# A change to a kernel

A Trainium2 kernel in Tile. Each change is traced through the code before it is run; then its result is given, and at the end why.

## The inputs

From the reference program:

~~~python
D_MODEL = 1024
BATCH = 1
SEQ = 1024
DEPTH = 1
HEAD_DIM = 64
N_HEADS_DIL = 8
N_HEADS_SB = 8
D_DIL = N_HEADS_DIL * HEAD_DIM
D_SB = N_HEADS_SB * HEAD_DIM
D_MIX = D_DIL + D_SB
DILATION_PATTERNS = ((128, 1), (512, 4), (2048, 16))
SB_BLOCK = 128
N_GROUPS = 4
EXPERTS_PER_GROUP = 8
N_EXPERTS = N_GROUPS * EXPERTS_PER_GROUP
TOP_K = 2
D_FF_EXPERT = D_MODEL // 2
MOE_BLOCK = 128
NORM_EPS = 1e-6
kernel_name = "hymba_dilated_stickbreak_hmoe_block"
_drawn_inputs = setup_inputs
def setup_inputs(seed: int = 0) -> dict:
    key = jax.random.key(seed)
    ks = jax.random.split(key, 16)
    d = D_MODEL
    def nrm(k, shape, std):
        return jax.random.normal(k, shape, jnp.float32) * std
    return {
        "x": nrm(ks[0], (BATCH, SEQ, d), 1.0),
        "c": nrm(ks[1], (BATCH, d), 1.0),
        "w_ada": nrm(ks[2], (DEPTH, d, 6 * d), 0.5 * d ** -0.5),
        "b_ada": nrm(ks[3], (DEPTH, 6 * d), 0.02),
        "g_mix": 1.0 + nrm(ks[4], (DEPTH, d), 0.02),
        "w_in": nrm(ks[5], (DEPTH, d, 3 * D_MIX), d ** -0.5),
        "g_dil_out": 1.0 + nrm(ks[6], (DEPTH, D_DIL), 0.02),
        "g_sb_out": 1.0 + nrm(ks[7], (DEPTH, D_SB), 0.02),
        "w_out": nrm(ks[8], (DEPTH, D_MIX, d), D_MIX ** -0.5),
        "g_ffn": 1.0 + nrm(ks[9], (DEPTH, d), 0.02),
        "w_group": nrm(ks[10], (DEPTH, d, N_GROUPS), d ** -0.5),
        "w_expert": nrm(ks[11], (DEPTH, d, N_EXPERTS), d ** -0.5),
        "w_gate": nrm(ks[12], (DEPTH, N_EXPERTS, d, D_FF_EXPERT), d ** -0.5),
        "w_up": nrm(ks[13], (DEPTH, N_EXPERTS, d, D_FF_EXPERT), d ** -0.5),
        "w_down": nrm(ks[14], (DEPTH, N_EXPERTS, D_FF_EXPERT, d), D_FF_EXPERT ** -0.5),
        "g_final": 1.0 + nrm(ks[15], (d,), 0.02),
    }
def setup_inputs(seed=0):
    import zlib
    import numpy as np
    out = dict(_drawn_inputs(seed))
    spreads = {}
    factors = {'g_mix': 6.093, 'g_dil_out': 8.0, 'g_sb_out': 8.0, 'g_ffn': 6.319, 'g_final': 2.863}
    for name, (base, spread) in spreads.items():
        noise = np.random.default_rng([zlib.crc32(name.encode()), seed]).standard_normal(out[name].shape)
        drawn = base * np.exp(spread * noise) if base else spread * noise
        out[name] = __import__('jax').numpy.asarray(drawn.astype(out[name].dtype))
    for name, factor in factors.items():
        out[name] = (out[name] * factor).astype(out[name].dtype)
    return out
~~~

## The kernel

This version passes the check below. Parts that the changes do not touch are left out, as marked.

~~~python
import numpy as np
import concourse.bass as bass
import concourse.bacc as bacc
import concourse.tile as tile
from concourse import mybir
from concourse.bass_utils import run_bass_kernel_spmd
F32 = mybir.dt.float32
F32R = mybir.dt.float32r
BF16 = mybir.dt.bfloat16
I32 = mybir.dt.int32
U32 = mybir.dt.uint32
AF = mybir.ActivationFunctionType
ALU = mybir.AluOpType
AX = mybir.AxisListType
PSUM = bass.MemoryType.PSUM
DRAM = bass.MemoryType.DRAM
T = 1024
D = 1024
KT = 8
NE = 32
CAP = 96
EPS = 1e-6
NSLOT = 49
ROW = 1028
BIG = 1.0e30
L7 = 3
LAG = 2
OSP = 24
LDS = [10, 11, 12, 13, 14, 15, 18, 24, 30, 36, 36]
PACE = 3
VADD = 2
XA, TA, DA = 6, 4, 5
LLX = 36
SLX = 4
LT = 24
PLO = ()
class Units:
    def __init__(self, items=()):
        self.items = [i if isinstance(i, tuple) else (i, 1, None) for i in items]
        self.total = sum(i[1] for i in self.items)
        self.spent = 0
    def upto(self, frac):
        while self.items and self.spent + self.items[0][1] / 2 <= frac * self.total:
            fn, cost, ready = self.items[0]
            if ready is not None and not ready():
                return
            self.items.pop(0)
            self.spent += cost
            fn()
    def take(self, n):
        for _ in range(n):
            fn, cost, _ = self.items.pop(0)
            self.spent += cost
            fn()
    def rest(self):
        self.take(len(self.items))
def build(nc, tc, I, out, cap=CAP):
    from contextlib import ExitStack
    ctx = ExitStack()
    pool = lambda name, bufs, **kw: ctx.enter_context(tc.tile_pool(name=name, bufs=bufs, **kw))
    cp = pool("const", 1)
    up = pool("u", NSLOT)
    sp = pool("small", 2)
    pS = pool("psS", 2, space=PSUM)
    pB = pool("psB", 4, space=PSUM)
    dp = pool("dram", 1, space=DRAM)
    V, A, G, PE = nc.vector, nc.scalar, nc.gpsimd, nc.tensor
    GATE = [0]
    def load(dst, src):
        d = nc.sync.dma_start(dst, src)
        if not GATE[0]:
            return
        queue_after(d, act_now())
    def act_now():
        return next(i for i in reversed(nc.cur_bb.bb.instructions) if i.engine == mybir.EngineType.Activation)
    def queue_after(d, ins):
        tc.add_manual_dep(d.ins, ins.name, mybir.DependencyInfo(
            mybir.DependencyClass.Sync, mybir.DependencyReason.DATA), reason="order of transfers")
    def slot(name, dt=F32):
        return up.tile([128, ROW], dt, name=name, tag="u")[:, :1024]
    def bank(name, shape=(128, 512)):
        return pB.tile(list(shape), F32, name=name, tag="b")
    def wide(name):
        return pS.tile([128, 1024], F32, name=name, tag="S")
    def f32(ap):
        return ap.bitcast(F32)
    ident = cp.tile([128, 128], F32, name="ident")
    identb = cp.tile([128, 128], BF16, name="identb")
    negb = cp.tile([128, 128], BF16, name="negb")
    trib = cp.tile([128, 128], BF16, name="trib")
    onesb = cp.tile([128, 128], BF16, name="onesb")
    ones = cp.tile([128, 128], F32, name="ones")
    iot = cp.tile([128, NE], F32, name="iot")
    tid = cp.tile([128, KT], I32, name="tid")
    cols = cp.tile([128, 80], F32, name="cols")
    wr = cp.tile([128, KT, 36], F32, name="wr")
    eps = cp.tile([128, 1], F32, name="eps")
    nc.sync.dma_start(cols, I["cols"])
    nc.sync.dma_start(ident, I["ident"])
    G.memset(eps, EPS)
    G.memset(ones, 1.0)
    G.memset(onesb, 1.0)
    modc = cp.tile([128, 48], F32, name="modc")
    amix = cp.tile([128, KT], F32, name="amix")
    affn = cp.tile([128, KT], F32, name="affn")
    b_ada = cols[:, 0:48]
    g_mix, g_ffn = cols[:, 48:56], cols[:, 56:64]
    g_out = cols[:, 64:72]
    def rsqrt(dst, ss, n, scale):
        t = sp.tile([128, 4, n], F32, name="rs", tag="rs%d" % n)
        v, h, u, q = (t[:, i] for i in range(4))
        V.tensor_scalar(v, ss, scale, EPS, op0=ALU.mult, op1=ALU.add)
        V.tensor_scalar(q.bitcast(I32), v.bitcast(I32), -0.5, 1597463007.0, op0=ALU.mult, op1=ALU.add)
        V.tensor_scalar(h, v, -0.5, None, op0=ALU.mult)
        for i in range(3):
            if n == 1:
                V.scalar_tensor_tensor(u, q, h, q, op0=ALU.mult, op1=ALU.mult)
            else:
                V.tensor_mul(u, q, q)
                V.tensor_mul(u, u, h)
            V.scalar_tensor_tensor(dst if i == 2 else q, u, 1.5, q, op0=ALU.add, op1=ALU.mult)
    mod3 = modc.rearrange("p (v k) -> p v k", v=6)
    bad3 = b_ada.rearrange("p (v k) -> p v k", v=6)
# ... lines 124 to 126 left out
    for k in range(KT):
        t = slot(f"xT{k}")
        nc.sync.dma_start(t, I["xT"][k * 128:(k + 1) * 128, :])
        xT.append(t)
    sc = slot("sc")
    A.activation(sc, cb, AF.Silu)
    def ada(v, k):
        w = slot(f"wada{v}_{k}")
        r = v * 1024 + k * 128
        load(w, I["w_adaT"][r:r + 128, :])
        return w
    def ada_red(w, v, k):
        V.tensor_tensor_reduce(w, w, sc, op0=ALU.mult, op1=ALU.add, scale=1.0, scalar=0.0,
                               accum_out=modc[:, v * 8 + k:v * 8 + k + 1])
    def load_wqk(i):
        raw = slot(f"wqk{i}")
        load(raw, I["wqk"][i])
        return raw
    def load_wv(m, s):
        raw = slot(f"wv{m}_{s}")
        load(raw, I["wv"][m, :, s * 1024:(s + 1) * 1024])
        return raw
    wa, wraw = {}, {}
    for k in range(KT):
        wa[k] = (ada(1, k), ada(0, k))
        if k == 0:
            wraw[0], wraw[1], wraw[2] = load_wqk(0), load_wqk(1), load_wv(0, 0)
        elif k == 2:
            wraw[3] = load_wv(0, 1)
    sq = [slot("xsq0")] + [slot(f"xsq{k}") for k in range(1, KT)]
# ... lines 157 to 163 left out
    def mod_k(k):
        ada_red(wa[k][0], 1, k)
        ada_red(wa[k][1], 0, k)
        V.tensor_add(mod3[:, 0:2, k], mod3[:, 0:2, k], bad3[:, 0:2, k])
        V.scalar_tensor_tensor(amix[:, k:k + 1], modc[:, 8 + k:9 + k], 1.0, g_mix[:, k:k + 1],
                               op0=ALU.add, op1=ALU.mult)
    mod_k(0)
    rx = cp.tile([128, KT], F32, name="rx")
    rsqrt(rx, ssx, KT, 1.0 / D)
    Rps = wide("Rps")
    dgs = slot("dgs")
    for k in range(KT):
        dg = dgs[:, k * 128:(k + 1) * 128]
        V.tensor_scalar_mul(dg, ident, rx[:, k:k + 1])
        PE.matmul(Rps[:, k * 128:(k + 1) * 128], ones, dg, start=True, stop=True)
    wsp = {}
    for i in range(4):
        hi, lo = slot(f"w0_{i}h", F32R), slot(f"w0_{i}l", F32R)
        if i == 3:
            Rb = slot("Rb")
            A.activation(Rb, Rps, AF.Copy)
        A.activation(hi, wraw[i], AF.Copy)
        (G if i > 1 else V).tensor_sub(lo, wraw[i], f32(hi))
        wsp[i] = [w.rearrange("p (k c) -> p k c", k=KT if i < 2 else 4) for w in (hi, lo)]
    hh, hl = [], []
    pw = [wide("pj0"), wide("pj1")]
    pb = [bank(f"pj{i}") for i in range(4)]
    acc = dp.tile([T, D], F32, name="acc")
    rows = dp.tile([4, 1024], F32, name="rows")
    def ada_units():
        us = []
        st = {}
        def fetch(v, k):
            st[v, k] = ada(v, k)
        def red(v, k):
            ada_red(st[v, k], v, k)
        order = [(v, k) for v in (2, 4, 3, 5) for k in range(KT)]
        for i, (v, k) in enumerate(order):
            us.append(lambda v=v, k=k: (fetch(v, k), red(v, k)))
        def fin():
            V.tensor_add(modc[:, 16:48], modc[:, 16:48], b_ada[:, 16:48])
            V.scalar_tensor_tensor(affn, modc[:, 32:40], 1.0, g_ffn, op0=ALU.add, op1=ALU.mult)
            for i, src in enumerate((modc[:, 16:24], affn, modc[:, 24:32], modc[:, 40:48])):
                nc.sync.dma_start(rows[i].rearrange("(k p) -> p k", p=128), src)
        us.append(fin)
        return us
    def split(raw, name, hi=A, lo=V):
        h = slot(name + "h", F32R)
        l = slot(name + "l", F32R)
        (A.copy if hi is A else hi.tensor_copy)(h, raw)
        lo.tensor_sub(l, raw, f32(h))
        return h, l
    QK, evacs = {}, []
    def flush():
        for fn in evacs:
            fn()
        evacs.clear()
    def qk_alloc(p, which):
        if which == 0:
            QK[p] = dict(sa=slot(f"sa{p}", F32R), sb=slot(f"sb{p}", F32R))
        else:
            QK[p].update(ka=slot(f"ka{p}", F32R), kb=slot(f"kb{p}", F32R), kl=slot(f"kl{p}", F32R))
    def qk_evac(p, which, c, ps):
        t = QK[p]
        if which == 0:
            A.activation(t["sa"][0:64, c], ps[0:64], AF.Copy)
            A.activation(t["sb"][64:128, c], ps[64:128], AF.Copy)
            V.tensor_sub(t["sa"][64:128, c], ps[0:64], f32(t["sa"][0:64, c]))
            V.tensor_sub(t["sb"][0:64, c], ps[64:128], f32(t["sb"][64:128, c]))
        else:
            A.activation(t["ka"][0:64, c], ps[0:64], AF.Copy)
            A.activation(t["kb"][64:128, c], ps[64:128], AF.Copy)
            A.activation(t["ka"][64:128, c], ps[0:64], AF.Copy)
            A.activation(t["kb"][0:64, c], ps[64:128], AF.Copy)
            V.tensor_sub(t["kl"][0:64, c], ps[0:64], f32(t["ka"][0:64, c]))
            V.tensor_sub(t["kl"][64:128, c], ps[64:128], f32(t["kb"][64:128, c]))
    def qk_units(p):
        st = {}
        def fetch(which):
            st["raw", which] = load_wqk(2 * p + which)
        def prep(which):
            hi, lo = split(st.pop(("raw", which)), f"w{which}{p}")
            st[which] = (hi.rearrange("p (k c) -> p k c", k=KT), lo.rearrange("p (k c) -> p k c", k=KT))
        def mm(which, half, k0):
            if k0 == 0:
                if half == 0:
                    qk_alloc(p, which)
                st["ps"] = bank(f"pj{p}_{which}_{half}")
            ps = st["ps"]
            hi, lo = st[which]
            c = slice(half * 512, half * 512 + 512)
            for k in (k0, k0 + 1):
                PE.matmul(ps, hi[:, k, :], hh[k][:, c], start=(k == 0), stop=False)
                PE.matmul(ps, hi[:, k, :], hl[k][:, c], start=False, stop=False)
                PE.matmul(ps, lo[:, k, :], hh[k][:, c], start=False, stop=(k == KT - 1))
            if k0 == 6:
                evacs.append(lambda: qk_evac(p, which, c, ps))
        out = []
        for which in (0, 1):
            ms = [(lambda w=which, h=h, k=k0: mm(w, h, k)) for h in (0, 1) for k0 in (0, 2, 4, 6)]
            out.append((lambda w=which: fetch(w), lambda w=which: prep(w), ms))
        return out
    VV = {}
    def v_units(m):
        st = {}
        def fetch():
            for s in (0, 1):
                st["raw", s] = load_wv(m, s)
        def prep():
            for s in (0, 1):
                hi, lo = split(st.pop(("raw", s)), f"wv{m}_{s}", hi=V)
                st["h", s] = hi.rearrange("p (k c) -> p k c", k=4)
                st["l", s] = lo.rearrange("p (k c) -> p k c", k=4)
        def mm(tt, k0):
            if k0 == 0:
                if tt == 0:
                    VV[m] = [slot(f"v{m}_{s}").rearrange("p (t c) -> p t c", t=4) for s in (0, 1)]
                st["ps"] = bank(f"pv{m}_{tt}", (128, 256))
            ps = st["ps"]
            c = slice(tt * 128, tt * 128 + 128)
            for k in range(k0, k0 + 4):
                wh, wl = st["h", k // 4][:, k % 4], st["l", k // 4][:, k % 4]
                PE.matmul(ps, hh[k][:, c], wh, start=(k == 0), stop=False)
                PE.matmul(ps, hh[k][:, c], wl, start=False, stop=False)
                PE.matmul(ps, hl[k][:, c], wh, start=False, stop=(k == KT - 1))
            if k0 == 4:
                A.activation(VV[m][tt // 4][:, tt % 4], ps, AF.Copy)
        return [(fetch, prep, [(lambda t=tt, k=k0: mm(t, k)) for tt in range(KT) for k0 in (0, 4)])]
    oT_dram = dp.tile([4, 128, 4, 256], F32, name="oT_dram")
    osum = {}
    OT, OG, r_out, Bt = {}, {}, {}, {}
    ready = set()
    S, P, PT = {}, {}, {}
    def info(s):
        p, i = divmod(s, 16)
        if p == KT - 1:
            return p, 2 * (3 - i // 4) + i % 4 // 2, i % 2, False
        return p, i // 2, i % 2, p < 4
    def load_bias(p):
        for hd in (0, 1):
            Bt[p, hd] = slot(f"B{p}_{hd}")
            load(Bt[p, hd], I["bias"][2 * p + hd])
    def qk(s_):
        p, qb, hd, dil = info(s_)
        t = QK[p]
        L = T - 128 * qb
        s = wide(f"S{s_}")
        S[s_] = s
        q = slice(qb * 128, qb * 128 + 128)
        sq, kk = (t["sa"], t["ka"]) if hd == 0 else (t["sb"], t["kb"])
        r = slice(0, 64) if hd == 0 else slice(64, 128)
        for c0 in range(0, L, 512):
            n = min(512, L - c0)
            kc = slice(qb * 128 + c0, qb * 128 + c0 + n)
            o = s[:, c0:c0 + n]
            last = dil or c0 > 0
            PE.matmul(o, sq[:, q], kk[:, kc], start=True, stop=False)
            PE.matmul(o, sq[r, q], t["kl"][r, kc], start=False, stop=last)
            if not last:
                PE.matmul(s[:, 0:128], identb, negb, start=False, stop=True)
    def soft_a(s_):
        p, qb, hd, dil = info(s_)
        L = T - 128 * qb
        s = S.pop(s_)[:, :L]
        e = slot(f"P{s_}")
        P[s_] = [e]
        if dil:
            e = e[:, :L]
            st = sp.tile([128, 4], F32, name=f"st{s_}", tag="st", bufs=4)
            V.tensor_tensor_reduce(e, s, Bt[p, hd][:, :L], op0=ALU.add, op1=ALU.min, scale=-0.125,
                                   scalar=BIG, accum_out=st[:, 0:1])
            A.activation(e, e, AF.Exp, bias=st[:, 0:1], scale=-1.0, accum_out=st[:, 2:3])
            P[s_].append(st)
        else:
            k = slot(f"K{s_}")
            A.activation(k[:, :L], s, AF.Sigmoid, scale=-0.125)
            A.activation(e[:, :L], s, AF.Sigmoid, scale=0.125)
            P[s_].append(k)
    def soft_b(s_):
        p, qb, hd, dil = info(s_)
        L = T - 128 * qb
        b, k = P[s_]
        if dil:
            V.reciprocal(k[:, 3:4], k[:, 2:3])
            V.tensor_scalar_mul(b[:, :L], b[:, :L], k[:, 3:4])
        else:
            V.tensor_tensor_scan(k[:, :L], k[:, :L], k[:, :L], 1.0, op0=ALU.mult, op1=ALU.bypass)
            V.tensor_mul(b[:, 1:L], b[:, 1:L], k[:, 0:L - 1])
    def trans(s_):
        p, qb, hd, dil = info(s_)
        g, qo = qb // 2, qb % 2
        nj = KT - 2 * g
        if qo == 0:
            PT[p, g, hd] = [slot(f"PT{s_}_{x}").rearrange("p (j q) -> p j q", j=4)
                            for x in range((nj + 3) // 4)]
        e = P.pop(s_)[0]
        for x in range((nj + 3) // 4):
            j0, j1 = max(4 * x, qo), min(4 * x + 4, nj)
            if j1 <= j0:
                continue
            tp = bank(f"tp{s_}_{x}").rearrange("p (j q) -> p j q", j=4)
            for jl in range(j0, j1):
                PE.transpose(tp[:, jl - 4 * x, :], e[:, (jl - qo) * 128:(jl - qo) * 128 + 128], ident)
            dst = PT[p, g, hd][x][:, j0 - 4 * x:j1 - 4 * x, qo * 128:qo * 128 + 128]
            if dil or (s_ + x) % 4 == 0:
                A.activation(dst, tp[:, j0 - 4 * x:j1 - 4 * x, :], AF.Copy)
            else:
                V.tensor_copy(dst, tp[:, j0 - 4 * x:j1 - 4 * x, :])
    def pv(p, g):
        nj = KT - 2 * g
        ps = bank(f"o{p}_{g}", (128, 256))
        if p >= 4:
            if p == 4:
                OG[g] = slot(f"og{g}").rearrange("p (i q) -> p i q", i=4)
            dst = OG[g][:, p - 4]
        else:
            if g == 0:
                OT[p] = slot(f"oT{p}").rearrange("p (g q) -> p g q", g=4)
            dst = OT[p][:, g]
        order = list(range(1, nj)) + [0]
        pt = [PT.pop((p, g, hd)) for hd in (0, 1)]
        for n, jl in enumerate(order):
            j = 2 * g + jl
            w = 256 if jl else 128
            for hd in (0, 1):
                c = (p % 2) * 128 + hd * 64
                PE.matmul(ps[hd * 64:hd * 64 + 64, 0:w], VV[p // 2][j // 4][:, j % 4, c:c + 64],
                          pt[hd][jl // 4][:, jl % 4, 0:w],
                          start=(n == 0), stop=(n == nj - 1))
        A.activation(dst, ps, AF.Copy)
        squares(p, g, dst)
        if p == 7:
            split_o(1, g, OG.pop(g), slice(3, 4))()
        elif p < 4 and g == 3:
            nc.sync.dma_start(oT_dram.rearrange("g r i q -> r i g q")[:, p], OT.pop(p))
    def squares(p, g, src):
        grp = p // 4
        if p % 4 == 0 and grp not in osum:
            osum[grp] = slot(f"osum{grp}").rearrange("p (g q) -> p g q", g=4)
        if p % 4 == 0:
            G.tensor_mul(osum[grp][:, g], src, src)
        else:
            sq = sp.tile([128, 256], F32, name=f"osq{p}_{g}", tag="osq", bufs=1)
            G.tensor_mul(sq, src, src)
            G.tensor_add(osum[grp][:, g], osum[grp][:, g], sq)
    for grp in (0, 1):
        r_out[grp] = cp.tile([128, KT], F32, name=f"r_out{grp}")
    def norm_tiles(grp, t0, t1):
        ss = bank(f"sso{grp}_{t0}", (128, KT))
        for tt in range(t0, t1):
            PE.matmul(ss[:, tt:tt + 1], osum[grp][:, tt // 2, tt % 2 * 128:tt % 2 * 128 + 128], ones[:, 0:1],
                      start=True, stop=True)
        rsqrt(r_out[grp][:, t0:t1], ss[:, t0:t1], t1 - t0, 1.0 / 512)
    bc = {}
    WO, OS, X1 = {}, {}, {}
    def load_bc(i, name):
        bc[name] = slot("bc_" + name)
        load(bc[name], rows[i:i + 1, :].broadcast_to([128, 1024]))
    def load_wo(k):
        WO[k] = slot(f"wo{k}")
        load(WO[k], I["w_out"][k * 128:(k + 1) * 128, :])
    def gate_wo(k, eng):
        eng.tensor_mul(WO[k], WO[k], bc["gate"])
    def split_wo(k):
        raw = WO[k]
        hi, lo = WO[k] = (slot(f"wo{k}h", F32R), slot(f"wo{k}l", F32R))
        A.activation(hi, raw, AF.Copy, scale=g_out[:, k:k + 1])
        return lambda: V.scalar_tensor_tensor(lo, raw, g_out[:, k:k + 1], f32(hi), op0=ALU.mult, op1=ALU.subtract)
    OS = {}
    def load_o(g):
        OT["d", g] = slot(f"oTr{g}").rearrange("p (i q) -> p i q", i=4)
        load(OT["d", g], oT_dram[g])
    def split_o(grp, g, raw, part=slice(0, 4)):
        if (grp, g) not in OS:
            OS[grp, g] = tuple(slot(f"o{grp}{g}{n}", F32R).rearrange("p (i q) -> p i q", i=4) for n in "hl")
        hi, lo = OS[grp, g]
        A.activation(hi[:, part], raw[:, part], AF.Copy)
        return lambda: V.tensor_sub(lo[:, part], raw[:, part], f32(hi[:, part]))
    def load_x1(tt, src):
        X1[tt] = slot(f"x1_{tt}")
        load(X1[tt], src[tt * 128:tt * 128 + 128, :])
    def out_mm(grp, tt, h):
        g, c = tt // 2, slice(tt % 2 * 128, tt % 2 * 128 + 128)
        n = slice(h * 512, h * 512 + 512)
        o = bank(f"op{grp}_{tt}_{h}")
        oh, ol = OS[grp, g]
        for i in range(4):
# ... lines 451 to 453 left out
            PE.matmul(o, ol[:, i, c], wh[:, n], start=False, stop=(i == 3))
        if grp == 1 and tt % 2 == 0 and h == 0:
            norm_tiles(1, tt, tt + 2)
        V.scalar_tensor_tensor(X1[tt][:, n], o, r_out[grp][:, tt:tt + 1], X1[tt][:, n],
                               op0=ALU.mult, op1=ALU.add)
    def x1_store(tt):
        nc.sync.dma_start(acc[tt * 128:tt * 128 + 128, :], X1.pop(tt))
    TL = [6, 7, 4, 5, 2, 3, 0, 1]
    def out_units():
        us = []
        put = lambda f, cost=0: us.append((f, cost, None))
        low = {}
        def start():
            GATE[0] = 1
            load_bc(0, "gate")
            for k in range(4):
                load_wo(k)
            load_o(3)
            load_o(2)
            for tt in TL[:2]:
                load_x1(tt, I["x"])
        def wsplit(k):
            low["w", k] = split_wo(k)
        def osplit(g):
            low["o", g] = split_o(0, g, OT.pop(("d", g)))
        put(start)
        put(lambda: None, 2)
        put(lambda: gate_wo(0, V))
        put(lambda: gate_wo(1, G))
        put(lambda: osplit(3))
        put(lambda: (wsplit(0), gate_wo(2, V)), 1)
        put(lambda: (low.pop(("o", 3))(), low.pop(("w", 0))(), wsplit(1), gate_wo(3, G)), 1)
        put(lambda: (low.pop(("w", 1))(), wsplit(2)), 1)
        put(lambda: (low.pop(("w", 2))(), wsplit(3)), 1)
        put(lambda: low.pop(("w", 3))())
        for n, tt in enumerate(TL):
            k, g = 4 + n // 2, tt // 2
            put(lambda t=tt: out_mm(0, t, 0), 2)
            if n + 2 < KT:
                put(lambda t=TL[n + 2]: load_x1(t, I["x"]))
            if n % 2 == 0:
                put(lambda k=k: load_wo(k))
                if g > 0:
                    put(lambda g=g: osplit(g - 1))
            else:
                put(lambda k=k: gate_wo(k, G))
                if g > 1:
                    put(lambda g=g: load_o(g - 2))
            put(lambda t=tt: out_mm(0, t, 1), 2)
            if n % 2 == 0:
                if g > 0:
                    put(lambda g=g: low.pop(("o", g - 1))())
                if k > 4:
                    put(lambda k=k: low.pop(("w", k - 1))())
            else:
                put(lambda k=k: wsplit(k))
            put(lambda t=tt: x1_store(t))
        put(lambda: low.pop(("w", 7))())
        return us
    h2d = dp.tile([T, ROW], F32, name="h2d")
    lst = dp.tile([cap * NE, 1], I32, name="lst")
    ini = cp.tile([cap, NE], I32, name="ini")
    G.memset(ini, 4095)
    nc.sync.dma_start(lst.rearrange("(s e) c -> s (e c)", e=NE), ini)
    csum = cp.tile([128, NE], BF16, name="csum")
    G.memset(csum, 0.0)
    wov = cp.tile([128, NE, KT], F32, name="wov")
    lg8s = [cp.tile([128, 8], F32, name=f"lg8_{i}") for i in (0, 1)]
    for t8 in lg8s:
        G.memset(t8, -BIG)
    R = {}
    scat = []
    def small(tt, shape, name, dt=F32):
        return sp.tile([128] + list(shape), dt, name=f"{name}{tt}", tag=name)
    def route0(tt):
        h2 = H2.pop(tt)
        h2T = slot(f"h2T_{tt}")
        for x in (0, 1):
            tp = bank(f"h2p{tt}_{x}")
            for i in range(4):
                k = 4 * x + i
                PE.transpose(tp[:, i * 128:(i + 1) * 128], h2[:, k * 128:(k + 1) * 128], ident)
            A.activation(h2T[:, x * 512:(x + 1) * 512], tp, AF.Copy)
        R[tt] = h2T
    def logits(tt):
        h2T = R[tt]
        lt = bank(f"lt{tt}", (36, 128))
        for k in range(KT):
            PE.matmul(lt, wr[:, k, :], h2T[:, k * 128:(k + 1) * 128], start=(k == 0), stop=(k == KT - 1))
        lts = h2T[:36, 0:128]
        A.activation(lts, lt, AF.Copy)
        R[tt] = lts
    def route1(tt):
# ... lines 547 to 557 left out
        V.tensor_tensor(lge.rearrange("p (g e) -> p g e", g=4), lp[:, 4:36].rearrange("p (g e) -> p g e", g=4),
                        pen.unsqueeze(2).broadcast_to([128, 4, 8]), op=ALU.add)
        me, ie, ief = z([8], "me"), z([8], "ie", U32), z([2], "ief")
        V.max(out=me, in_=lge)
# ... lines 562 to 564 left out
        V.tensor_scalar(o1, iot, ief[:, 0:1], None, op0=ALU.is_equal)
        V.scalar_tensor_tensor(cc, iot, ief[:, 1:2], o1, op0=ALU.is_equal, op1=ALU.add)
        V.tensor_scalar(o2, iot, ief[:, 1:2], None, op0=ALU.is_equal)
        nm, eg, sg, e2 = z([2], "nm"), z([4], "eg"), z([1], "sg"), z([1], "e2")
# ... lines 569 to 573 left out
    def route2(tt):
# ... lines 575 to 580 left out
        rk, j1 = z([2], "rk"), z([NE], "j1")
        V.tensor_tensor_reduce(j1, o1, rp, op0=ALU.mult, op1=ALU.add, scale=1.0, scalar=0.0,
                               accum_out=rk[:, 0:1])
        V.tensor_tensor_reduce(j1, o2, rp, op0=ALU.mult, op1=ALU.add, scale=1.0, scalar=0.0,
                               accum_out=rk[:, 1:2])
        ov, ds_, di = z([2], "ov"), z([2], "ds"), z([2], "di", I32)
        V.tensor_scalar(ov, rk, float(cap), 1.0e6, op0=ALU.is_ge, op1=ALU.mult)
        V.scalar_tensor_tensor(ds_, rk, float(NE), ief, op0=ALU.mult, op1=ALU.add)
        V.tensor_add(di, ds_, ov)
        V.tensor_add(csum, csum, cc)
        for c in (0, 1):
# ... lines 592 to 594 left out
            for p in scat:
                tc.declare_no_dep(g.ins, p, reason="each place is taken once")
            scat.append(g.ins)
        r["rk"] = rk
    def route3(tt):
# ... lines 600 to 619 left out
    def norm2(tt):
        c = slice(tt * 128, tt * 128 + 128)
        x1 = X1.pop(tt)
        nc.sync.dma_start(acc[c, :], x1)
        h2 = slot(f"h2_{tt}")
        ss2 = sp.tile([128, 2], F32, name=f"ss2_{tt}", tag="ss2")
        r2 = sp.tile([128, 1], F32, name=f"r2_{tt}", tag="r2")
        for h in (0, 1):
            n = slice(h * 512, h * 512 + 512)
            A.activation(h2[:, n], x1[:, n], AF.Square, accum_out=ss2[:, h:h + 1])
        H2[tt] = (x1, h2, ss2, r2)
    def norm2b(tt, late):
        c = slice(tt * 128, tt * 128 + 128)
        x1, h2, ss2, r2 = H2[tt]
        V.tensor_add(ss2[:, 0:1], ss2[:, 0:1], ss2[:, 1:2])
        rsqrt(r2, ss2[:, 0:1], 1, 1.0 / D)
        for h in (0, 1):
            n = slice(h * 512, h * 512 + 512)
            V.scalar_tensor_tensor(h2[:, n], x1[:, n], r2, bc["a"][:, n], op0=ALU.mult, op1=ALU.mult)
            (V if late or h < VADD else G).tensor_add(h2[:, n], h2[:, n], bc["sh"][:, n])
        nc.sync.dma_start(h2d[c, 0:1024], h2)
        H2[tt] = h2
    EW, ES, XE, ST = {}, {}, {}, {}
    fetched = []
    order = [("G", 0, k) for k in range(KT)]
    order.insert(XA, ("X", 1, 0))
    for e in range(NE):
        nxt = [("G", e + 1, k) for k in range(KT)] if e + 1 < NE else []
        if e + 2 < NE:
            nxt.insert(XA, ("X", e + 2, 0))
        order += nxt[:TA] + [("T", e, 0)] + nxt[TA:DA] + [("D", e, f) for f in range(4)] + [("Y", e, 0)] + nxt[DA:]
    wseq = [o for o in order if o[0] in "GD"]
    wpos = {o: n for n, o in enumerate(wseq)}
    loaded, splitted, after = [0], [0], [None]
    def load_to(n):
        while loaded[0] < min(n, len(wseq)):
            kind, e, i = wseq[loaded[0]]
            c = i if kind == "G" else KT + i
            w = slot(f"ew{e}_{c}")
            d = nc.sync.dma_start(w, I["we"][e, :, c * 1024:(c + 1) * 1024])
            if after[0] is None:
                queue_after(d, act_now())
                if len(fetched) >= PACE:
                    queue_after(d, fetched[-PACE])
                fetched.append(d.ins)
            else:
                queue_after(d, after[0])
            EW[kind, e, i] = w
            loaded[0] += 1
    def split_to(n):
        while splitted[0] < min(n, len(wseq)):
            o = wseq[splitted[0]]
            ES[o] = split(EW.pop(o), "es%s%d_%d" % o, lo=G if splitted[0] % 12 in PLO else V)
            splitted[0] += 1
    PRE = [0]
    def end_units():
        p0 = lambda f: (f, 0, None)
        us = [p0(lambda: (load_bc(1, "a"), load_bc(2, "sh"), load_x1(TL[0], acc), load_x1(TL[1], acc)))]
        for n in range(KT + 3):
            rdy = (lambda g=TL[n] // 2: g in ready) if n < KT else None
            if n < KT:
                us.append((lambda t=TL[n]: out_mm(1, t, 0), 2, rdy))
                if n + 2 < KT:
                    us.append(p0(lambda t=TL[n + 2]: load_x1(t, acc)))
            if 1 <= n <= KT:
                us.append(p0(lambda t=TL[n - 1], n=n: norm2b(t, n >= KT - 1)))
            if 2 <= n < KT + 2:
                us.append((lambda t=TL[n - 2]: logits(t), 1, None))
            if n < KT:
                us.append((lambda t=TL[n]: (out_mm(1, t, 1), norm2(t)), 2, None))
            if 2 <= n < KT + 2:
                us.append(p0(lambda t=TL[n - 2]: route1(t)))
            if 1 <= n <= KT:
                us.append((lambda t=TL[n - 1]: route0(t), 0.5, None))
            if n >= 3:
                us.append(p0(lambda t=TL[n - 3]: route2(t)))
                us.append(p0(lambda t=TL[n - 3]: route3(t)))
            us.append(p0(lambda n=n: load_to(LOADS[n])))
        return us
    LOADS = LDS
    jobs = {0: qk_units(1), 1: qk_units(2) + v_units(1), 2: qk_units(3), 3: qk_units(4) + v_units(2),
            4: qk_units(5), 5: qk_units(6) + v_units(3), 6: qk_units(7), 7: []}
    flat = [(p, j) for p in range(KT) for j in jobs[p]]
    work = {p: [] for p in range(KT)}
    seq = []
    for n, (p, (fetch, prep, ms)) in enumerate(flat):
        seq.append((p, fetch, prep, ms))
    for n, (p, fetch, prep, ms) in enumerate(seq):
        items = list(ms)
        h = len(items) // 2
        if n + 1 < len(seq):
            items.insert(h, seq[n + 1][2])
        if n + 2 < len(seq):
            items.insert(1, seq[n + 2][1])
        work[p] += items
    for k in range(KT):
        a = slot(f"hh{k}", F32R)
        b = slot(f"hl{k}", F32R)
        (V if k == 0 else G).tensor_mul(xT[k], xT[k], Rb)
        V.tensor_scalar(xT[k], xT[k], amix[:, k:k + 1], modc[:, k:k + 1], op0=ALU.mult, op1=ALU.add)
        A.activation(a, xT[k], AF.Copy)
        if k + 1 < KT:
            mod_k(k + 1)
        V.tensor_sub(b, xT[k], f32(a))
        if k == 4:
            seq[0][1]()
            seq[1][1]()
            load_bias(0)
        if k == 6:
            seq[0][2]()
        hh.append(a)
        hl.append(b)
        for i in (0, 1):
            hi, lo = wsp[i]
            for half in (0, 1):
                c = slice(half * 512, half * 512 + 512)
                ps = pw[i][:, c]
                PE.matmul(ps, hi[:, k, :], a[:, c], start=(k == 0), stop=False)
                PE.matmul(ps, lo[:, k, :], a[:, c], start=False, stop=False)
                PE.matmul(ps, hi[:, k, :], b[:, c], start=False, stop=(k == KT - 1))
        wh, wl = (w[:, k % 4] for w in wsp[2 + k // 4])
        for tt in range(KT):
            c = slice(tt * 128, tt * 128 + 128)
            ps = pb[tt // 2][:, (tt % 2) * 256:(tt % 2) * 256 + 256]
            PE.matmul(ps, a[:, c], wh, start=(k == 0 and tt % 2 == 0), stop=False)
            PE.matmul(ps, a[:, c], wl, start=False, stop=False)
            PE.matmul(ps, b[:, c], wh, start=False, stop=(k == KT - 1 and tt % 2 == 1))
    au = ada_units()
    for i, u in enumerate(au):
        work[i // 11].insert(3 * (i % 11) + 2, u)
    ou = out_units()
    OSPLIT = OSP
    work[6] += ou[:OSPLIT]
    work[7] = ou[OSPLIT:] + end_units()
    nc.sync.dma_start(wr, I["wr"])
    cst = slot("cst")
    nc.sync.dma_start(cst[:, 0:256], I["masks"])
    V.tensor_copy(negb, cst[:, 0:128])
    V.tensor_copy(trib, cst[:, 128:256])
    V.tensor_copy(identb, ident)
    G.iota(iot, pattern=[[1, NE]], base=0, channel_multiplier=0, allow_small_or_imprecise_dtypes=True)
    G.iota(tid, pattern=[[128, KT]], base=0, channel_multiplier=1)
    VV[0] = [slot(f"v0_{s_}").rearrange("p (t c) -> p t c", t=4) for s_ in (0, 1)]
    for i in range(4):
        (V.tensor_copy if i % 2 else A.copy)(VV[0][i // 2][:, 2 * (i % 2):2 * (i % 2) + 2],
                                             pb[i].rearrange("p (t c) -> p t c", t=2))
    for which in (0, 1):
        qk_alloc(0, which)
        for half in (0, 1):
            c = slice(half * 512, half * 512 + 512)
            qk_evac(0, which, c, pw[which][:, c])
    units = Units(work[0])
    units.take(5)
    NS = 128
    pend, last, fresh, late = list(range(NS)), [], set(), []
    for s_ in range(NS + L7 + 1):
        if s_ < NS:
            p, i = divmod(s_, 16)
            wgt = [0.35 + (T - 128 * info(16 * p + j)[1]) / 1024 for j in range(16)]
            tot = sum(wgt)
            if i == 0 and p:
                units.rest()
                flush()
                units = Units(work[p])
            if i == 0 and p < 3:
                load_bias(p + 1)
            qk(s_)
            soft_a(s_)
        if 1 <= s_ <= NS:
            soft_b(s_ - 1)
        flush()
        if s_ < NS:
            units.upto((sum(wgt[:i]) + 0.5 * wgt[i]) / tot)
        ready.update(fresh)
        fresh.clear()
        todo = [t for t in pend if t <= s_ - (L7 if t >= 112 else LAG)]
        for fn in late:
            fn()
        late.clear()
        for t in todo:
            trans(t)
            pend.remove(t)
            pp, qb, hd, dil = info(t)
            if pp == 7 and qb % 2 == 1 and hd == 0:
                late.append(split_o(1, qb // 2, OG[qb // 2], slice(0, 3)))
        if s_ < NS:
            units.upto(sum(wgt[:i + 1]) / tot)
        else:
            units.upto(1.0)
        for t in last:
            pp, qb, hd, dil = info(t)
            if qb % 2 == 1 and hd == 1:
                pv(pp, qb // 2)
                if pp == 7:
                    fresh.add(qb // 2)
        last = todo
        if s_ == 64 + 8:
            norm_tiles(0, 0, KT)
    ready.update(fresh)
    units.rest()
    load_bc(3, "gate2")
    ls = cp.tile([cap, NE], I32, name="ls")
    G.dma_start(ls, lst.rearrange("(s e) c -> s (e c)", e=NE))
    def load_x(e):
        xe = up.tile([128, ROW], F32, name=f"xe{e}", tag="u")
        G.memset(xe[:cap], 0.0)
        g = G.indirect_dma_start(out=xe[:cap], out_offset=None, in_=h2d[:],
                                 in_offset=bass.IndirectOffsetOnAxis(ap=ls[:, e:e + 1], axis=0),
                                 bounds_check=T - 1, oob_is_err=False)
        XE[e] = xe
        if e == 1:
            after[0] = g.ins
    def xpose(e):
        xe = XE.pop(e)
        xh, xl = slot(f"xh{e}", F32R), slot(f"xl{e}", F32R)
        xh = xh[:, :KT * cap].rearrange("p (k t) -> p k t", k=KT)
        xl = xl[:, :KT * cap].rearrange("p (k t) -> p k t", k=KT)
        for s in (0, 1):
            tp = bank(f"xp{e}_{s}", (128, 4, cap))
            for i in range(4):
                k = 4 * s + i
                PE.transpose(tp[:, i, :], xe[:cap, k * 128:(k + 1) * 128], ident[:cap, :cap])
            A.activation(xh[:, 4 * s:4 * s + 4], tp, AF.Copy)
            V.tensor_sub(xl[:, 4 * s:4 * s + 4], tp, f32(xh[:, 4 * s:4 * s + 4]))
        wt = sp.tile([cap, 1], F32, name=f"wt{e}", tag="wt", bufs=3)
        G.tensor_scalar(wt, xe[:cap, 1026:1027], float(e), xe[:cap, 1025:1026], op0=ALU.is_equal, op1=ALU.mult)
        G.tensor_add(wt, wt, xe[:cap, 1024:1025])
        ST[e] = dict(xh=xh, xl=xl, wt=wt)
    def mm3(ps, ah, al, o, i, n):
        hi, lo = ES.pop(o)
        for a, w, first, last in ((ah, hi, i == 0, False), (ah, lo, False, False), (al, hi, False, i == n - 1)):
            for c in (0, 512):
                PE.matmul(ps[:cap, c:c + 512], a[:, i, :], w[:, c:c + 512], start=first, stop=last)
    def gate_up(e, k):
        st = ST[e]
        if k == 0:
            st["gu"] = wide(f"gu{e}")
        mm3(st["gu"], st["xh"], st["xl"], ("G", e, k), k, KT)
        if k == KT - 1:
            ps = st.pop("gu")
            act = slot(f"act{e}")
            A.activation(act[:cap, 0:512], ps[:cap, 0:512], AF.Silu)
            V.tensor_mul(act[:cap, 0:512], act[:cap, 0:512], ps[:cap, 512:1024])
            st["act"] = act
    def act_t(e):
        st = ST[e]
        act = st.pop("act")
        at = slot(f"at{e}", F32R)
        st["ah"] = at[:, 0:4 * cap].rearrange("p (k t) -> p k t", k=4)
        st["al"] = at[:, 512:512 + 4 * cap].rearrange("p (k t) -> p k t", k=4)
        tp = bank(f"ap{e}", (128, 4, cap))
        for f in range(4):
            PE.transpose(tp[:, f, :], act[:cap, f * 128:(f + 1) * 128], ident[:cap, :cap])
        A.activation(st["ah"], tp, AF.Copy)
        V.tensor_sub(st["al"], tp, f32(st["ah"]))
    def down(e, f):
        st = ST[e]
        if f == 0:
            st["y"] = wide(f"y{e}")
        mm3(st["y"], st["ah"], st["al"], ("D", e, f), f, 4)
    def finish(e):
        st = ST.pop(e)
        ps = st["y"]
        ys = slot(f"ys{e}")
        if e < NE - 1:
            A.activation(ys[:cap], ps[:cap], AF.Copy, scale=st["wt"])
            (G if e < NE - 2 else V).tensor_mul(ys[:cap], ys[:cap], bc["gate2"][:cap])
            add_rows(e, ys)
        else:
            V.scalar_tensor_tensor(ys[:cap], ps[:cap], st["wt"], bc["gate2"][:cap], op0=ALU.mult, op1=ALU.mult)
            V.tensor_add(XL[:cap], XL[:cap], ys[:cap])
            f_square(-1, XL, cap)
            ST["last"] = ys
    def add_rows(e, ys):
        G.indirect_dma_start(out=acc[:], out_offset=bass.IndirectOffsetOnAxis(ap=ls[:, e:e + 1], axis=0),
                             in_=ys[:cap], in_offset=None, bounds_check=T - 1, oob_is_err=False,
                             compute_op=ALU.add)
    ssf = cp.tile([128, KT + 1], F32, name="ssf")
    rf = cp.tile([128, KT + 1], F32, name="rf")
    FX, FY = [], {}
    def f_load():
        for tt in range(KT):
            x = slot(f"fx{tt}")
            nc.sync.dma_start(x, acc[tt * 128:tt * 128 + 128, :])
            FX.append(x)
        G.memset(XL[:cap], 0.0)
        G.indirect_dma_start(out=XL[:cap], out_offset=None, in_=acc[:],
                             in_offset=bass.IndirectOffsetOnAxis(ap=ls[:, NE - 1:NE], axis=0),
                             bounds_check=T - 1, oob_is_err=False)
        G.memset(ssf, 1.0)
    def f_square(tt, x, n=128):
        FY[tt] = slot(f"fy{tt}")
        A.activation(FY[tt][:n], x[:n], AF.Square, accum_out=ssf[:n, tt + 1:tt + 2])
    def f_out(tt):
        x, y = FX[tt], FY.pop(tt)
        if tt not in (1, 3, 5):
            V.scalar_tensor_tensor(y, x, rf[:, tt + 1:tt + 2], gf, op0=ALU.mult, op1=ALU.mult)
        else:
            A.activation(y, x, AF.Copy, scale=rf[:, tt + 1:tt + 2])
            G.tensor_mul(y, y, gf)
        nc.sync.dma_start(out[tt * 128:tt * 128 + 128, :], y)
    LL, SL = LLX, SLX
# ... lines 922 to 926 left out
    for o in order:
        kind, e, i = o
        if kind in "GD":
            load_to(max(loaded[0], wpos[o] + LL - wpos[o] * LT // len(wseq)))
            split_to(wpos[o] + SL)
        if kind == "G":
            gate_up(e, i)
        elif kind == "X":
            xpose(e)
            if e + 2 < NE:
                load_x(e + 2)
        elif kind == "T":
            act_t(e)
        elif kind == "D":
            down(e, i)
        else:
            finish(e)
            if e == NE - 2:
                XL, gf = slot("xlast"), slot("gf")
                nc.sync.dma_start(gf, I["g_final"].broadcast_to([128, 1024]))
                f_load()
        if e == NE - 1 and kind == "D" and i == 3:
            for tt in range(4):
                f_square(tt, FX[tt])
# ... lines 951 to 966 left out
    cmax = cp.tile([128, 1], F32, name="cmax")
    cmi = cp.tile([128, 1], I32, name="cmi")
    V.reduce_max(cmax, cnt, axis=AX.X)
    V.tensor_copy(cmi, cmax)
    wovd = dp.tile([128, NE, KT], F32, name="wovd")
    rv = nc.values_load(cmi[0:1, 0:1], min_val=0, max_val=T)
    with tc.If(rv > cap):
        add_rows(NE - 1, ST.pop("last"))
        nc.sync.dma_start(wovd, wov)
        with tc.For_i(0, NE, 1) as e:
# ... lines 977 to 979 left out
            wc = sp.tile([128, KT], F32, name="wc")
            nc.sync.dma_start(wc, wovd[:, bass.ds(e, 1), :].rearrange("p o t -> p (o t)"))
            work2 = [[slot(f"o{n}{i}") for n in ("x", "xt", "act", "ys", "ac")] for i in (0, 1)]
            for tt in range(KT):
                c = slice(tt * 128, tt * 128 + 128)
                x, xt, act, y, a = work2[tt % 2]
                nc.sync.dma_start(x, h2d[c, 0:1024])
# ... lines 987 to 1015 left out
        for tt in range(KT):
            x = slot(f"ofx{tt}")
            nc.sync.dma_start(x, acc[tt * 128:tt * 128 + 128, :])
            fx.append(x)
        for tt in range(KT):
            x = fx[tt]
            y = slot(f"ofy{tt}")
            ss = sp.tile([128, 2], F32, name=f"ssf_{tt}", tag="ssf")
# ... lines 1024 to 1044 left out
def layout(x, c, w_ada, b_ada, g_mix, w_in, g_dil_out, g_sb_out, w_out, g_ffn,
# ... lines 1046 to 1070 left out
    arrays = dict(x=xr, xT=cc(xr.T), c=cc(c.reshape(1, 1024)), w_adaT=cc(w_ada[0].T), cols=cols,
                  wqk=cc(wqk), wv=cc(wv), w_out=cc(w_out[0]), wr=cc(wr), we=cc(we),
                  g_final=cc(g_final.reshape(1, 1024)))
    arrays.update(constants())
    return arrays
def kernel(**inputs):
    arrays = layout(**inputs)
    nc = bacc.Bacc("TRN2", target_bir_lowering=False, num_devices=1)
    I = {k: nc.dram_tensor(k, v.shape, mybir.dt.from_np(v.dtype), kind="ExternalInput").ap()
         for k, v in arrays.items()}
    out = nc.dram_tensor("out", (T, D), F32, kind="ExternalOutput").ap()
    with tile.TileContext(nc) as tc:
        with tc.manual_schedule():
            build(nc, tc, I, out)
    r = run_bass_kernel_spmd(nc, [arrays], core_ids=[0])
    o = np.asarray(r.results[0]["out"])
    return np.ascontiguousarray(o[::-1]).reshape(1, T, D)
~~~

## The check

Each version is built for the chip and then run in the instruction-level simulator with its race detector on. The run must end, and the outputs must be finite and agree with the reference within bounds. A version can fail by a data race, a semaphore race, a deadlock, NaN or inf, wrong values, a read of memory that it has not written, or a refusal by the build. The simulator fills memory that was never written with NaN and refuses most reads of bytes that still belong to an earlier tile. Tile gives a tile its slot at its first write; tiles of one tag take their slots in the order in which the code first writes them, while other ready work may be reordered; a deadlock over slots is found when the kernel is built.

## Change 1, to the kernel above

~~~diff
--- before.py
+++ after.py
@@ -24,6 +24,13 @@
 ROW = 1028
 BIG = 1.0e30
 L7 = 3
+WG0 = 1.3
+WG1 = 1.0
+WG2 = 0.7
+DEF = 0
+ORD = ["qabupt", "qabutup", "qabutp"]
+ADAS = [(0, 11, 2, 3), (1, 11, 2, 3), (2, 11, 2, 3)]
+BI = 10
 LAG = 2
 OSP = 24
 LDS = [10, 11, 12, 13, 14, 15, 18, 24, 30, 36, 36]
@@ -258,6 +265,8 @@
                 PE.matmul(ps, lo[:, k, :], hh[k][:, c], start=False, stop=(k == KT - 1))
             if k0 == 6:
                 evacs.append(lambda: qk_evac(p, which, c, ps))
+                if not DEF:
+                    flush()
         out = []
         for which in (0, 1):
             ms = [(lambda w=which, h=h, k=k0: mm(w, h, k)) for h in (0, 1) for k0 in (0, 2, 4, 6)]
@@ -745,8 +754,12 @@
             PE.matmul(ps, a[:, c], wl, start=False, stop=False)
             PE.matmul(ps, b[:, c], wh, start=False, stop=(k == KT - 1 and tt % 2 == 1))
     au = ada_units()
-    for i, u in enumerate(au):
-        work[i // 11].insert(3 * (i % 11) + 2, u)
+    i = 0
+    for p, n, at, step in ADAS:
+        for j in range(n):
+            work[p].insert(at + step * j, au[i + j])
+        i += n
+    assert i == len(au)
     ou = out_units()
     OSPLIT = OSP
     work[6] += ou[:OSPLIT]
@@ -775,43 +788,48 @@
     for s_ in range(NS + L7 + 1):
         if s_ < NS:
             p, i = divmod(s_, 16)
-            wgt = [0.35 + (T - 128 * info(16 * p + j)[1]) / 1024 for j in range(16)]
+            wgt = [(WG0 if p < 4 else WG1 if p < 7 else WG2) + (T - 128 * info(16 * p + j)[1]) / 1024 for j in range(16)]
             tot = sum(wgt)
             if i == 0 and p:
                 units.rest()
                 flush()
                 units = Units(work[p])
-            if i == 0 and p < 3:
+            if i == BI and p < 3:
                 load_bias(p + 1)
-            qk(s_)
-            soft_a(s_)
-        if 1 <= s_ <= NS:
-            soft_b(s_ - 1)
-        flush()
-        if s_ < NS:
-            units.upto((sum(wgt[:i]) + 0.5 * wgt[i]) / tot)
-        ready.update(fresh)
-        fresh.clear()
+        steps = ORD[0 if p < 4 else 1 if p < 7 else 2]
+        n = 0
         todo = [t for t in pend if t <= s_ - (L7 if t >= 112 else LAG)]
-        for fn in late:
-            fn()
-        late.clear()
-        for t in todo:
-            trans(t)
-            pend.remove(t)
-            pp, qb, hd, dil = info(t)
-            if pp == 7 and qb % 2 == 1 and hd == 0:
-                late.append(split_o(1, qb // 2, OG[qb // 2], slice(0, 3)))
-        if s_ < NS:
-            units.upto(sum(wgt[:i + 1]) / tot)
-        else:
-            units.upto(1.0)
-        for t in last:
-            pp, qb, hd, dil = info(t)
-            if qb % 2 == 1 and hd == 1:
-                pv(pp, qb // 2)
-                if pp == 7:
-                    fresh.add(qb // 2)
+        for c in steps:
+            if c == "q" and s_ < NS:
+                qk(s_)
+            elif c == "a" and s_ < NS:
+                soft_a(s_)
+            elif c == "b" and 1 <= s_ <= NS:
+                soft_b(s_ - 1)
+            elif c == "f":
+                flush()
+            elif c == "u":
+                n += 1
+                units.upto((sum(wgt[:i]) + n / steps.count("u") * wgt[i]) / tot if s_ < NS else 1.0)
+            elif c == "t":
+                ready.update(fresh)
+                fresh.clear()
+                for fn in late:
+                    fn()
+                late.clear()
+                for t in todo:
+                    trans(t)
+                    pend.remove(t)
+                    pp, qb, hd, dil = info(t)
+                    if pp == 7 and qb % 2 == 1 and hd == 0:
+                        late.append(split_o(1, qb // 2, OG[qb // 2], slice(0, 3)))
+            elif c == "p":
+                for t in last:
+                    pp, qb, hd, dil = info(t)
+                    if qb % 2 == 1 and hd == 1:
+                        pv(pp, qb // 2)
+                        if pp == 7:
+                            fresh.add(qb // 2)
         last = todo
         if s_ == 64 + 8:
             norm_tiles(0, 0, KT)
~~~

### Trace

1. The diff, hunk by hunk.
   - Constants: `WG0/WG1/WG2`, `DEF`, `ORD`, `ADAS`, `BI`.
   - `mm` in `qk_units`: flushes `evacs` at once. Touches bank tag "b" (4 bufs) and the `sa..kl` slots of tag "u" (49).
   - ada insertion: driven by `ADAS`; positions in `work`.
   - Main loop: new weights, `load_bias` at i == 10, and order strings. These are "qabupt" for p<4, "qabutup" for p 4..6 and "qabutp" for p 7. Touches P, PT, OG, OS, `late`, `ready` and slot lifetimes.

2. ada. `for p, n, at, step in ADAS` inserts at `2 + 3*j`. The old code used `3 * (i % 11) + 2` in `work[i // 11]`. There are 32 units plus `fin`, 33 = 3*11, so the assert holds. First trip is work[0] at 2, middle i=16 is work[1] at 17, last i=32 is work[2] at 32. The lists are identical.

3. Immediate flush. `evacs.append(...)` comes right after the matmul with `stop=(k == KT - 1)`, k=7. Can `qk_evac` read an unfinished bank? All 24 matmuls of that half precede it in code, and Tile's tracking makes ACT and DVE wait on them. `c` and `ps` belong to that `mm` call. DVE subtracts read `t["sa"][0:64]` after the ACT copy. `qk_alloc(p, which)` ran at k0 == 0. The bank is freed earlier than before, so pressure on tag "b" falls. No "f" in `ORD` leaves nothing pending, because `evacs` is always emptied.

4. Names. The loop now binds `c` to a letter, and also `n`, `steps`; the ada loop binds `at`, `step`. The printed nested functions that use `c` or `n` assign their own, and later build-level uses reassign them. `units.upto(X if s_ < NS else 1.0)` parses as intended; for s_ 128..131 p stays 7. With two "u", n/2 gives 0.5 then 1; with one it gives 1.

5. Bias. Bt[0] is loaded inside the hh loop. At s_=10, 26 and 42 Bt[1], Bt[2], Bt[3] load; first reads are at s_=16, 32, 48. Every p<4 has its bias before its first `soft_a`, and the load occupies 2 slots for a shorter time.

6. p before t for p<4. `pv` uses `last`, set by the previous iteration. For p=0, g=0: i=3 is transposed at s_=5 and `pv(0,0)` runs at s_=6, before `trans(4)`. PT[0,0,0] and PT[0,0,1] both exist. At the boundary t=63 is transposed at 65 and `pv(3,3)` runs at 66, now under "qabutup". `norm_tiles(0, ...)` at 72 still follows it. Trans of s_-2 follows `soft_b(s_-1)` in every string.

7. p = 7, `ready` and `late`. g=3: t=114 (qb 7, hd 0) is transposed at 117 and appends the lo split. That runs at the start of "t" in 118. t=115 is transposed at 118, `pv(7,3)` runs at 119 and writes part 3:4. `ready` gains 3 at "t" of 120, and the unit can run at 121. hi and lo are complete by then. Last group: t=126 at 129, late at 130, t=127 at 130, pv at 131, then `ready.update(fresh)` and `units.rest()`. Nothing is read under a name before it is written.

8. Slots are the real question: can tag "u" need a 50th live tile, which the build would report as a deadlock? Count p=1, s_=16+10. Live: QK[1] 5, QK[2] 5, VV[0] 2, first VV[1] tile 1, hh/hl 16, sc, osum and OT 3, biases 4, v splits 4, two raw tiles: 42. Scores: e for three steps, PT of g=1 four: 7. Total 49. The old order held e 2, PT 4 + 1 there, also 49. At i=14: 44 + 3 + 2 = 49. At i=6 the later bias leaves two spare.

9. p=5, i=6, where weight 1.0 slows the units. Base: QK 10, VV 2, hh/hl 16, OG 4, osum 1 = 33. First "u" reaches (5.25+6+0.8125)/25*38 = 18.3, so the second w_qk split (2), v splits (4) and one raw are live: 40. `trans` then first-writes the g=1 tiles. At x=0: e 3, k 1, PT 5 = 9. At x=1 all transposes of that e are done: e 2, k 1, PT 6 = 9. Total 49. The v `prep` runs at i=5: peak 41 with e 3, k 1, PT 4 = 49. `soft_a` at i=6: 40 + e 3 + k 2 + PT 4 = 49, which the old order also reached. It fits with nothing spare.

10. p=6. After qk_units(7), hh/hl release 16 slots before `start` takes 9. The estimate stays near 44.

11. p=7. Work cost: 24 left of `ou` plus 44 of `end_units` = 68. Both versions stop at the g=3 gate, then at the g=2 gate with spent 32.5. The new one resumes at 125 instead of 124, before `trans(122)`, so one more e is live. Base: QK 5, VV 2, OG 2, osum 1, WO[4..7] 8, bc 2, OS[1,2] 2, expert weights 12 = 34. After the load of TL[5]: X1 of four tiles, h2, h2T = 6. Scores: e 4, k 1, PT 4 = 9. Total 49 again. The old order meets 49 at `soft_a(126)`: base 33, hi of g=1, 5 norm tiles, 10 for scores. The g=1 burst at 129 comes after QK[7] is free and is near 43.

12. The count relies on `route1` not holding h2T past its own call; its lines are partly left out. `out_mm` too is partly left out; `WO` 4..7 for group 1 is inferred from the split order.

13. PSUM. Tag "S" has 2 bufs: `qk` writes and `soft_a` reads within the same iteration in all strings. Tag "b": one open projection bank plus a transient tp, op, sso or o bank stays within 4. The Trainium skill says any two engines must not touch one bank and quadrant together. Each bank is one tile, and Tile serialises engine pairs inside it.

14. New operands: none; every instruction is an old one in a new place. The DRAM tensors `acc`, `rows` and `oT_dram` keep their write-before-read order: `fin` stays in work[2] and the stores of p<4 end at 66, well before `load_o` in work[6]. No semaphore is written by hand.

15. Weighing. Data order, names and gates all close. The riskiest new access is the burst at s_=125, with the first write of `x1_` for TL[5] closed by the 49 count against `NSLOT = 49`; next is `trans` at p=5, i=6. Both fit exactly, so a miscount could show as a slot deadlock at build. The forecast is a pass, with that as the remaining danger.

Verdict before the run: it passes the check (chance of passing: 80 in 100).

### Result

The version passed the check.

## Why change 1 passed

A near version deadlocked:

~~~text
DeadlockException: Deadlock detected!
Tile o0_1_1030 (needed by I-1031, InstMatmult from kernel.py::397) is waiting for a slot of tag 'b' of pool 'psB' (bufs=4); all of that tag's slots are held by pj1_0_0_679, pj1_0_1_775, pj1_1_0_856, pj1_1_1_1023.
If the tiles on a line above must be live at the same time, raise bufs= for their tag or give some of them another tag.
  line 1098, in kernel: with tile.TileContext(nc) as tc:
~~~

From that version to this one:

~~~diff
--- before.py
+++ after.py
@@ -25,6 +25,8 @@
 BIG = 1.0e30
 L7 = 3
-WG = 0.35
-DEF =  1
+WG0 = 1.3
+WG1 = 1.0
+WG2 = 0.7
+DEF = 0
 ORD = ["qabupt", "qabutup", "qabutp"]
 ADAS = [(0, 11, 2, 3), (1, 11, 2, 3), (2, 11, 2, 3)]
@@ -787,5 +789,5 @@
         if s_ < NS:
             p, i = divmod(s_, 16)
-            wgt = [WG + (T - 128 * info(16 * p + j)[1]) / 1024 for j in range(16)]
+            wgt = [(WG0 if p < 4 else WG1 if p < 7 else WG2) + (T - 128 * info(16 * p + j)[1]) / 1024 for j in range(16)]
             tot = sum(wgt)
             if i == 0 and p:
~~~

The easiest place to break was the set of four PSUM banks of tag "b". A projection half opens one in `mm`, and the only reader that lets it go is `qk_evac`, kept in `evacs` until `flush()`. The order strings "qabupt", "qabutup" and "qabutp" have no "f", so the loop's `elif c == "f"` arm never runs. With `DEF = 0`, `if not DEF: flush()` emits the copies directly after the k0 == 6 matmuls, and the bank can return before later work asks for one.

The near version has `DEF = 1` and the same strings. Its only remaining flush is the one under `if i == 0 and p`, first reached at s_ = 16. The two q and two k halves of `qk_units(1)` therefore kept all four banks: the message lists pj1_0_0, pj1_0_1, pj1_1_0 and pj1_1_1. `pv(0, 1)`, which comes at s_ = 10, then needed a fifth bank, o0_1, whose matmul precedes the evacuations in code order.

The rule, that a new tile waits until a slot of its tag is released, is in the message. The weights move the moment at which units are issued but supply no reader for the banks, so `DEF` is the line that matters. The weights alone with `DEF = 1` were not run. The build found the deadlock, so no program of that version reached a chip.

The trace in hindsight. The forecast was right. Step 3 decided it: "because `evacs` is always emptied" is exactly what the near version lacks, and step 13 adds the bank count of tag "b". Recounted: 33 ada units; 38 items in work[5] and 18.3 of them due at p=5, i=6; `pv(0,0)` at s_=6; 24 + 44 = 68 cost in work[7], with 32.5 spent at the g=2 gate.

The pass settles that tag "u" does not deadlock. It does not confirm the exact 49 totals of steps 8, 9 and 11, which rest partly on estimates. Step 15 ranked those slots as the riskiest, while the near run broke on banks. Step 12 names the reliance on left-out lines of `route1` and `out_mm`; the pass shows no fault there.

To carry over. When a change reorders a loop and drops a deferred flush step, check that every queued PSUM evacuation is still emitted before later code needs another bank of the same tag, and count the banks held until the next flush.
